# A change to a kernel

A Trainium2 kernel in Tile. Each change is traced through the code before it is run; then its result is given, and at the end why.

## The inputs

From the reference program:

~~~python
D_MODEL = 1024
BATCH = 1
SEQ = 512
DEPTH = 2
N_MIXERS = 4
RMS_EPS = 1e-6
LN_EPS = 1e-5
NEG_INF = -1e30
BIG = 1e9
D_FF = -(-8 * D_MODEL // (3 * 256)) * 256
CONV_WIDTH = 31
NSA_HEAD_DIM = 64
NSA_HEADS = D_MODEL // NSA_HEAD_DIM
NSA_KV_GROUPS = 4
NSA_CMP_BLOCK = 32
NSA_CMP_STRIDE = 16
NSA_SLC_BLOCK = 64
NSA_TOP_N = 16
NSA_LOCAL_BLOCKS = 2
NSA_WINDOW = 512
NSA_Q_CHUNK = 32
NSA_PROJ = NSA_HEADS * NSA_HEAD_DIM + 6 * NSA_KV_GROUPS * NSA_HEAD_DIM + 3 * NSA_HEADS
ROPE_THETA = 500000.0
ROPE_DIMS = NSA_HEAD_DIM // 4
S5_GROUP = 16
S5_STATE = 64
S5_N_GROUPS = D_MODEL // S5_GROUP
POOL_WINDOWS = (2, 4, 8, 16)
POOL_GROUP = D_MODEL // len(POOL_WINDOWS)
kernel_name = 'hybrid_conv_nsa_s5_pool_trunk'
~~~

The reference program's inputs, by name, type and shape:

~~~text
x: float32 [1, 512, 1024]
positions: int32 [512]
norm_mix: float32 [2, 1024]
norm_ffn: float32 [2, 1024]
ffn_w_in: float32 [2, 1024, 5632]
ffn_w_out: float32 [2, 2816, 1024]
conv_w_in: float32 [1, 1024, 2048]
conv_b_in: float32 [1, 2048]
conv_w_dw: float32 [1, 31, 1024]
conv_b_dw: float32 [1, 1024]
conv_ln_g: float32 [1, 1024]
conv_ln_b: float32 [1, 1024]
conv_w_out: float32 [1, 1024, 1024]
nsa_w_in: float32 [1, 1024, 2608]
nsa_q_gain: float32 [1, 64]
nsa_k_gain: float32 [1, 3, 64]
nsa_cmp_pos: float32 [1, 2, 32, 64]
nsa_cmp_w1: float32 [1, 2, 2048, 64]
nsa_cmp_b1: float32 [1, 2, 64]
nsa_cmp_w2: float32 [1, 2, 64, 64]
nsa_w_out: float32 [1, 1024, 1024]
s5_lam_re: float32 [0, 64, 64]
s5_lam_im: float32 [0, 64, 64]
s5_log_step: float32 [0, 64]
s5_b_re: float32 [0, 64, 64, 16]
s5_b_im: float32 [0, 64, 64, 16]
s5_c_re: float32 [0, 64, 16, 64]
s5_c_im: float32 [0, 64, 16, 64]
s5_d: float32 [0, 1024]
s5_w_glu: float32 [0, 1024, 2048]
s5_b_glu: float32 [0, 2048]
pool_w: float32 [0, 4, 256, 256]
pool_scale: float32 [0, 1024]
~~~

## The kernel

This version passes the check below. Parts that the changes do not touch are left out, as marked.

~~~python
import math
from contextlib import ExitStack
import numpy as np
import concourse.bass as bass
import concourse.tile as tile
from concourse import mybir
from concourse._compat import with_exitstack
F32 = mybir.dt.float32
F32R = mybir.dt.float32r
BF16 = mybir.dt.bfloat16
I32 = mybir.dt.int32
AF = mybir.ActivationFunctionType
ALU = mybir.AluOpType
AX = mybir.AxisListType
PSUM = bass.MemoryType.PSUM
P = 128
T = 512
D = 1024
NK = 8
FF = 2816
NF = 22
DH = 64
TAPS = 31
NCMP = 31
NEG = -1e30
RMS_EPS = 1e-6
LN_EPS = 1e-5
SCALE = DH ** -0.5
V_NM0, V_NF0, V_NM1, V_NF1 = 0, 8, 16, 24
V_BA, V_BG, V_BDW, V_LNG, V_LNB = 32, 40, 48, 56, 64
V_QG, V_KG, V_CB = 72, 73, 76
V_INVF, V_SGN, V_ISR, V_NISR = 78, 79, 80, 81
NVEC = 82
C_ID = 0
C_CADD = 128
C_CMUL = C_CADD + 256
NCST = C_CMUL + 128
N_MASK = 0
N_VM = 128
N_SEL = N_VM + 256
N_ST = N_SEL + 64
N_E = N_ST + 12
NNSA = N_E + 768
DVE_CONV = (0, 1)
PE_CONV = (2, 3, 4, 5, 6, 7)
LN_ORDER = (0, 1)
BAND_BUFS = 3
LOADED = 3
SPLIT = {7: 2}
EH = 2
TAPS_AT = {2: (2, 4), 3: (3, 5), 4: (3, 5), 5: (3, 5), 6: (7, 3, 3), 7: (4, 6, 3), 8: (4, 2)}
NLN = len(LN_ORDER)
PH_B = 48
NPH = PH_B + 8 * len(PE_CONV)
WARM0 = 10
WARMS = {"t": 8, "r": 9}
SUM_V = (0, 3)
QV_ORDER = (0, 1, 2, 3, 4, 5, 6, 7, 8, 9)
VW = (304, 256)
NSA_HOOKS = ("", "", "a", "b", "", "", "", "lc")
BESIDE = {
    2: {"b": "vc w"},
    3: {"b": "r0 r1 w"},
    4: {"b": "r2 w", 3: "m1 h1"},
    5: {"b": "r3 w i1 f0", 3: "s0123", 5: "y0 e0"},
    6: {"b": "r4 w f1", 4: "s45 ak", 5: "y1", 6: "e1", 7: "tk"},
    7: {"b": "ck w", 5: "bk r5"},
    8: {2: "n0 n1 mv w r6", 6: "N2 N3"},
    9: {"b": "x2 x3 d2 w r7", 4: "N4 N5 x4 x5"},
    10: {"b": "r8 w k2 d4", 2: "m0 h0", 4: "s6789 a0", 7: "t0"},
    11: {"b": "c0 w", 5: "b0 r9 i0"},
    12: {1: "q0 q1 w m0q r10", 5: "yc"},
    13: {1: "q2 q3 w r11 k4", 5: "p0", 6: "p1"},
}
# ... lines 75 to 81 stand in the diff
        "P3.1 P3.2  P3.3 P3.4  wd P3.5  w0 -  w1").split()
SQB = 4
Q2B = 4
FFN_H = ((1, 1), (3, 0))
NREG = 5
NST = NF - NREG
NB = 7
EARLY = 4
OPERAND_AT = {0: 0, 2: 1, 3: 2, 4: 3}
OUT_ORDER = [(m, b) for b in range(3) for m in range(2)] + [(m, b) for m in range(2, NK) for b in range(3)]
OUT_N = 256
EDGE = 24
APART = 16
def _two_pi_pieces():
    rest, out = 2.0 * math.pi, []
    for _ in range(4):
        e = math.floor(math.log2(rest))
        q = 2.0 ** (e - 4)
        piece = math.floor(rest / q) * q
        out.append(piece)
        rest -= piece
    out.append(float(np.float32(rest)))
    return out
class Ordered:
    def __init__(self, tc, eng, on):
        self.tc, self.eng, self.on = tc, eng, on
    def __getattr__(self, name):
        f = getattr(self.eng, name)
        def g(*a, **kw):
            z = f(*a, **kw)
            return self.tc.keep_in_program_order(z) if self.on[0] else z
        return g
class Engines:
    def __init__(self, tc, on):
        self.vector, self.scalar, self.tensor = (Ordered(tc, e, on) for e in (tc.nc.vector, tc.nc.scalar, tc.nc.tensor))
        self.gpsimd, self.sync = Ordered(tc, tc.nc.gpsimd, on), tc.nc.sync
@with_exitstack
def trunk(ctx: ExitStack, tc: tile.TileContext, A, out):
    order = [False]
    nc = Engines(tc, order)
    cst = ctx.enter_context(tc.tile_pool(name="cst", bufs=1))
    ctx.enter_context(tc.tile_pool(name="edge", bufs=1, side="right")).tile([P, EDGE], F32, name="edge")
    xp = ctx.enter_context(tc.tile_pool(name="xp", bufs=1))
    wp = ctx.enter_context(tc.tile_pool(name="wp", bufs=3))
    tp = ctx.enter_context(tc.tile_pool(name="tp", bufs=2))
    hx = [ExitStack()]
    hps = [hx[0].enter_context(tc.tile_pool(name="hp", bufs=1, reuse_waits="tile"))]
    cnt = [0]
    def nm(s):
        cnt[0] += 1
        return f"{s}_{cnt[0]}"
    units = []
    def add(name, i, cols):
        units.append((A[name][i], cols))
    for i in range(4):
        add("cw_s", i, 512)
    for i in range(14):
        add("cw_in", i, 1024)
    for i in range(4):
        add("cw_os", i, 1024)
    for i in range(4):
        add("cw_o", i, 1024)
    def add_ffn(l):
        for i in range(4):
            add("fw_s", l * 4 + i, 1024)
        n = 2 * (NREG - 2) + NST
        for i in range(n):
            add("fw_in", l * n + i, 1024)
        for m, b in OUT_ORDER:
            add("fw_o8", l * 16 + m * 2 + b, 1024) if b < 2 else add("fw_o6", l * 8 + m, 768)
    add_ffn(0)
    for i in range(4):
        add("nw_s", i, 1024)
    for i in range(4):
        add("nw_k", i, 1024)
    for z in QV_ORDER:
        if z < 8:
            add("nw_q", z, 1024)
        else:
            w = VW[z - 8]
# ... lines 162 to 231 left out
    cc = cst.tile([P, NCST], F32, name="cc")
    def load_tables():
        for t, n in ((cc, "cc"), (wdw, "wdw"), (ph, "ph")):
            nc.sync.dma_start(t, A[n])
    ident = cc[:, C_ID:C_ID + 128]
# ... lines 237 to 264 left out
    def warm(ps, n, behind=None):
        for _ in range(n):
            after(nc.tensor.matmul(ps.rearrange("p (a b) -> p a b", a=4), zb,
                                   zb[:, None, :].to_broadcast([P, 4, P]), start=True, stop=True), behind)
# ... lines 269 to 299 left out
    def norm_b(r, pool, tag):
        ps2 = pool.tile([P, T], F32, tag=tag, name=nm("rbc"))
        for t in range(4):
            held(nc.tensor.matmul(ps2[:, t * P:(t + 1) * P], r[:, t:t + 1].to_broadcast([P, P]), ident,
# ... lines 304 to 345 left out
    def conv_module():
        acc = new_acc()
        with ExitStack() as cx:
# ... lines 349 to 366 left out
            def make_band(j):
                t = cp.tile([P, 320, 16], F32, tag="bd", bufs=BAND_BUFS, name=f"bd{j}")
                for h in range(0, 320, 40):
                    pe(nc.gpsimd.tensor_tensor(
                        t[:, h:h + 40], i16[:, None, :].to_broadcast([P, 40, 16]),
                        wtab[:, j - LOADED, h:h + 40].unsqueeze(2).to_broadcast([P, 40, 16]), ALU.mult))
# ... lines 373 to 466 left out
            def conv_nb(i):
                j = PE_CONV.index(i)
                nb = cp.tile([P, 8, 64], F32, tag="c", bufs=2, name=f"nb{i}")
                pe(nc.gpsimd.tensor_tensor(
                    nb, ph[:, PH_B + 8 * j:PH_B + 8 * j + 8].unsqueeze(2).to_broadcast([P, 8, 64]),
                    sh["sp"][:, None, :].to_broadcast([P, 8, 64]), ALU.subtract))
# ... lines 473 to 523 left out
            def ln_tok():
# ... lines 525 to 531 left out
                nc.vector.tensor_reduce(st, ps[:, :, :, :, 0].rearrange("p t h e -> p e t h"), AX.X, ALU.add)
            def ln_rows():
                red = ct.tile([P, 64], F32, name="red", bufs=1)
                nc.vector.tensor_reduce(red, sh["G"].rearrange("p g t -> p t g"), AX.X, ALU.add)
# ... lines 536 to 550 left out
                for z, tag in ((rs, "pa"), (mr, "pst")):
                    pb = pa.tile([P, T], F32, tag=tag, name=nm("lnb"), bufs=1)
                    for b in range(4):
                        w = nc.tensor.matmul(by_phase(pb)[:, 2 * b:2 * b + 2], z[:, b:b + 1].to_broadcast([P, P]),
# ... lines 555 to 661 left out
    def ffn(acc, gnext, layer, between=None):
# ... lines 663 to 665 left out
        with ExitStack() as cx:
# ... lines 667 to 715 left out
                b11, b12, b21, b22 = (z[:, i * H:(i + 1) * H] for i in range(4))
                nc.vector.tensor_tensor(zt[:, :T].rearrange("p (a b) -> p a b", a=2),
                                        z[:, :T].rearrange("p (a b) -> p a b", a=2),
                                        z.rearrange("p (a b) -> p a b", a=2)[:, :, H:], ALU.subtract)
                nc.vector.tensor_tensor(zt[:, T:T + H], zt[:, :H], b22, ALU.add)
                nc.vector.tensor_tensor(zt[:, T + H:], b21, zt[:, T:T + H], ALU.subtract)
                h_ = sb.tile([P, NB * H], F32R, tag=f"bh{c}", name=nm("bh"))
                l_ = sb.tile([P, NB * H], F32R, tag=f"bl{c}", name=nm("bl"))
                nc.scalar.activation(h_[:, :H], b11, AF.Copy, scale=-1.0)
                nc.vector.scalar_tensor_tensor(l_[:, :H], b11, -1.0, h_[:, :H], ALU.mult, ALU.subtract)
                for d, e in ((slice(H, 3 * H), z[:, T:]), (slice(3 * H, NB * H), zt)):
                    nc.scalar.activation(h_[:, d], e, AF.Copy)
                    nc.vector.tensor_tensor(l_[:, d], e, h_[:, d], ALU.subtract)
                bh.append(h_)
                bl.append(l_)
            S, S2, raw, part = {}, {}, {}, {}
            def fw_x(n):
                return A["fw_x"][layer * NST + n]
            def s_load(n):
                if n < NST:
                    raw[n] = sw.tile([P, T], F32, tag="r22", bufs=2, name=nm("r22"))
                    nc.sync.dma_start(raw[n], fw_x(n)[:, :T])
            def s_pre(n):
                if n < NST:
                    S[n] = sw.tile([P, 2 * T], F32, tag="S", bufs=3, name=nm("S"))
                    pe(nc.gpsimd.dma_start(S[n], fw_x(n)[:, :2 * T]))
            def s_acc(n):
                if n < NST:
                    pe(nc.gpsimd.dma_start(S[n].rearrange("p (a b) -> p a b", a=2),
                                           fw_x(n)[:, None, 2 * T:].to_broadcast([P, 2, T]), accum_op=ALU.add))
            def s_add(n):
                if n < NST:
                    w = raws[u0 + n]
                    t = S2[n] = sw.tile([P, 2 * T], F32, tag="S2", name=nm("S2"))
                    pe(nc.gpsimd.tensor_tensor(t[:, :T], S[n][:, :T], w[:, :T], ALU.add))
                    pe(nc.gpsimd.tensor_tensor(t[:, T:], t[:, :T], w[:, T:2 * T], ALU.add))
            def s_part(n, key, *of):
                h_ = sw.tile([P, len(of) * T], F32R, tag=key + "h", name=nm("sh"))
                l_ = sw.tile([P, len(of) * T], F32R, tag=key + "l", name=nm("sl"))
                for i, z in enumerate(of):
                    c = slice(i * T, (i + 1) * T)
                    pe(nc.scalar.activation(h_[:, c], z, AF.Copy))
                    pe(nc.vector.tensor_tensor(l_[:, c], z, h_[:, c], ALU.subtract))
                part[n, key] = (h_, l_)
            def s_g1(n):
                if n < NST:
                    s_part(n, "ga", S[n][:, :T], S2[n][:, :T])
            def s_g2(n):
                s_part(n, "gb", S[n][:, T:], S2[n][:, T:])
            def product(ps, w, i, b, first, last):
                wh, wl = w
                for c in range(4):
                    k = slice(i * T + c * P, i * T + (c + 1) * P)
                    t = slice(b * H, (b + 1) * H)
                    for q, (p_, m_) in enumerate(((wh, bh), (wh, bl), (wl, bh))):
                        pe(nc.tensor.matmul(ps[:, :H], p_[:, k], m_[c][:, t], start=first and c == 0 and q == 0,
                                            stop=last and c == 3 and q == 2, skip_group_check=True))
            def copied(ps, tag):
                t = ft.tile([P, H], F32, tag=tag, name=nm(tag))
                pe(nc.scalar.activation(t, ps[:, :H], AF.Copy))
                return t
            def bank():
                return pm.tile([P, T], F32, tag="pm", name=nm("st"))
            def tail(q):
                product(q["a"], part[q["n"], "gc"], 0, 6, False, True)
                def post():
                    y, g = new_y(NREG + q["n"]), q["g"]
                    pe(nc.vector.tensor_tensor(y[:, :H], q["a"][:, :H], g[:, :H], ALU.mult))
                    pe(nc.vector.tensor_tensor(y[:, H:], q["t"], g[:, H:], ALU.mult))
                return post
            def finish(q):
                pe(nc.scalar.activation(q["g"], q["g"], AF.Silu))
                q["t"] = ft.tile([P, H], F32, tag="t22", name=nm("t22"))
                pe(nc.vector.tensor_tensor(q["t"], q["a"][:, :H], q["c5"], ALU.subtract))
            def pair(n, prev):
                q = dict(n=n, a=bank())
                last = n == NST - 1
                w1 = next_w(False)
                product(q["a"], w1, 0, 0, True, True)
                if prev:
# ... lines 796 to 804 stand in the diff
                post = tail(prev) if prev else None
                q["c5"] = copied(q["d"], "c5")
                if post:
                    post()
                w_hi(state["next"])
                w_lo()
                product(q["a"], part[n, "ga"], 1, 5, False, True)
                s_part(n, "gc", raw[n])
                b = bank()
                product(b, w1, 1, 1, True, True)
                c2 = copied(q["a"], "c2")
                s_g1(n + 1)
                if last:
                    product(q["a"], part[n, "gb"], 0, 4, False, True)
                product(q["d"], part[n, "gb"], 1, 2, False, True)
                g = q["g"] = ft.tile([P, T], F32, tag="g", name=nm("g"))
                pe(nc.vector.tensor_tensor(g[:, :H], b[:, :H], c1, ALU.subtract))
                if not last:
                    product(q["a"], part[n, "gb"], 0, 4, False, True)
                pe(nc.vector.tensor_tensor(g[:, H:], q["d"][:, :H], c2, ALU.subtract))
                return q
            act(0, pss[0], pss[1])
            act(1, pss[2], pss[3])
            u0 = state["next"] + 2 * (NREG - 2)
            for n in range(3):
                s_pre(n)
                s_load(n) if n < 2 else None
            for f in range(2, NREG):
                mids = []
                for z in range(2):
                    mids.append(proj_tile(pm, "pm"))
                    i = 2 * (f - 2) + z
                    if i in OPERAND_AT:
                        with tc.high_priority(offset=-120):
                            operand(OPERAND_AT[i])
                    if i < 2:
                        s_acc(i)
                    if i == 2 * (NREG - 2) - 2:
                        s_add(0)
                act(f, *mids)
            hx[0].close()
            hx[0] = ExitStack()
            hps[0] = hx[0].enter_context(tc.tile_pool(name="hp", bufs=1, reuse_waits="tile"))
            w_hi(state["next"])
            w_lo()
            s_g1(0)
            q = None
            for n in range(NST):
                q = pair(n, q)
            pss, w, ws = {0: bank()}, {0: next_w(False)}, {}
            def out_mm(m, fs):
                wh, wl = w[m]
                for f in fs:
                    c = slice(f % 8 * P, (f % 8 + 1) * P)
                    mm3(pss[m], wh[:, c], wl[:, c], ah[f], al[f], f == 0, f == NF - 1)
            def parts(*fs):
                for f in fs:
                    divide(f, fo)
            hold[0] = True
            out_mm(0, range(4))
            w_hi(state["next"])
            w_lo()
            finish(q)
            tail(q)()
            sx.close()
            fo = cx.enter_context(tc.tile_pool(name="fo", bufs=1, side="right", reuse_waits="tile"))
            parts(4, 5, 6, 7)
            pss[1] = bank()
            w[1] = next_w(False)
            out_mm(1, range(4))
            out_mm(0, range(4, 8))
            parts(8, 9, 10, 11)
            w_hi(state["next"])
            w_lo()
            out_mm(1, range(4, 8))
            parts(12, 13, 14, 15)
            w[0] = next_w(False)
            w_hi(state["next"])
            out_mm(0, range(8, 16))
            w_lo()
# ... lines 885 to 935 left out
    def nsa(acc, cosT, sinT, gnext):
# ... lines 937 to 944 left out
        def consts(p):
            z = qk.tile([P, T], F32, tag="q2", name="cn", bufs=Q2B)
            nc.sync.dma_start(z[:, :256], A["cn"][:, N_VM:N_VM + 256])
            ez = [qk.tile([64, T], F32, tag=t, name=nm("cne"), bufs=b) for t, b in (("q2", Q2B), ("sc", 1))]
# ... lines 949 to 970 left out
        def qk_rs(C, a, n):
# ... lines 972 to 977 left out
            def chain():
                b = p.tile([P, 4 * n], F32, tag="qb", name=nm("qb"))
                nc.vector.scalar_tensor_tensor(b.rearrange("p (t n) -> p t n", t=4),
                                               box["ms"].unsqueeze(2).to_broadcast([P, 4, n]), RMS_EPS, pt,
                                               ALU.mult, ALU.add)
                y = rsqrt(p, b, P, 4 * n, "qr")
                nc.vector.tensor_copy(y2[:, :, :, :n], y.rearrange("p (t n) -> p t n", t=4).unsqueeze(2)
                                      .to_broadcast([P, 4, 2, n]))
# ... lines 986 to 1005 left out
        qk = pool(qx, "qk", 1, side="right", reuse_waits="tile")
# ... lines 1007 to 1013 left out
        kr = [qk.tile([P, 16, 2, 32], F32, tag="S", name=f"kr{c}", bufs=3) for c in range(2)]
# ... lines 1015 to 1023 left out
        box = {}
# ... lines 1025 to 1041 left out
        def cmp_move(c):
            kb[c] = qk.tile([P, 8, 2, 66], F32, tag="S", name=f"kb{c}", bufs=3)
# ... lines 1044 to 1088 left out
        def k_move(c):
            k2s = []
            for par in range(2):
                hs = slice(par * 64, par * 64 + 64)
                k2 = qk.tile([P, T], F32, tag="q2", name=nm("k2"), bufs=Q2B)
# ... lines 1094 to 1129 left out
        def cmp_hid_b(c):
            hid, t = box["hid", c]
            nc.vector.tensor_scalar(t, t, 1.0, 0.5, ALU.add, ALU.mult)
            nc.vector.tensor_tensor(hid[:, :, :31], hid[:, :, :31], t, ALU.mult)
        def cmp_k():
            hid = box["hid", 0][0]
            for a in range(2):
                pk = p2.tile([P, DH], F32, tag="p2", name=nm("pk"))
                for par in range(2):
                    hs = slice(par * 64, par * 64 + 64)
                    nc.tensor.matmul(pk[hs, :32], w2[hs, 0, :], hid[hs, a, :], start=True, stop=True)
                kc = ap_.tile([P, 64], F32, name=f"kcb{a}")
                nc.gpsimd.memset(kc, 0.0)
                for par in range(2):
                    nc.vector.tensor_copy(kc[par * 64:par * 64 + 64, par * 32:par * 32 + 32],
                                          pk[par * 64:par * 64 + 64, :32])
                kcb.append(kc)
        def cmp_v1(a):
            h4 = box["h4", a] = kp.tile([P, 4, 32], F32, tag="h4", name=nm("h4"))
            nc.vector.tensor_copy(h4, box["hid", 1][0][:, a:a + 1, :].to_broadcast([P, 4, 32]))
        def cmp_v2(a):
            pks = box["pk", a] = [p2.tile([P, DH], F32, tag="p2", name=nm("pk")) for _ in range(2)]
            for par in range(2):
                hs = slice(par * 64, par * 64 + 64)
                nc.tensor.matmul(pks[par], box["h4", a][hs].rearrange("p r n -> p (r n)"), w2[hs, 1, :],
                                 start=True, stop=True)
        def cmp_v3(a):
            pks = box["pk", a]
            for jj in range(2):
                vm = kp.tile([P, P], F32, tag="vm", name=nm("vm"))
                for par in range(2):
                    b = jj * 128 + par * 64
                    nc.vector.tensor_tensor(vm[:, par * 64:par * 64 + 64], pks[par], C["z"][:, b:b + 64], ALU.mult)
                vch_ = ap_.tile([P, P], F32R, name=f"vch{a}{jj}")
                vcl_ = ap_.tile([P, P], F32R, name=f"vcl{a}{jj}")
                nc.scalar.activation(vch_, vm, AF.Copy)
                nc.vector.tensor_tensor(vcl_, vm, vch_, ALU.subtract)
                vcb[a, jj] = (vch_, vcl_)
        qst, pcT = {}, {}
        def pe(ins):
            return ins if order[0] else tc.keep_in_program_order(ins)
        def q_pair(p):
            a = p // 2
            sc = qk.tile([P, 4, 2, 64], F32, tag="sc", name=nm("sc"), bufs=1)
            def move(jj):
                q = oT[2 * p + jj]
                box["q2", jj] = []
                for par in range(2):
                    hs = slice(par * 64, par * 64 + 64)
                    q2 = qk.tile([P, T], F32, tag="q2", name=nm("q2"), bufs=Q2B)
                    for half in range(2):
                        nc.sync.dma_start(q2[half * 64:half * 64 + 64], q[hs])
                    box["q2", jj].append(q2)
            def stacks(jj):
                j = 2 * p + jj
                S2 = qk.tile([P, 1088], F32R, tag="S", name=nm("St"), bufs=3)
                for par in range(2):
                    ls = slice(64 - par * 64, 128 - par * 64)
                    q2 = box["q2", jj][par]
                    S = S2[:, par * T:par * T + T]
                    if p > 0 and par in STK_P:
                        nc.gpsimd.tensor_copy(S, q2)
                        nc.gpsimd.tensor_tensor(S[ls], q2[ls], S[ls], ALU.subtract)
                    else:
                        nc.scalar.activation(S, q2, AF.Copy)
                        behind(lambda S=S, q2=q2, ls=ls: nc.vector.tensor_tensor(S[ls], q2[ls], S[ls], ALU.subtract))
                    qst[j, par] = S
            def scores(jj):
                q = oT[2 * p + jj]
                ps = p2.tile([P, 4, 64], F32, tag="p2", name=nm("psc"))
                for t in range(4):
                    pe(nc.tensor.matmul(ps[:, t, :], q[:, t * P:(t + 1) * P], kcb[a], start=True, stop=True))
                nc.vector.scalar_tensor_tensor(
                    sc[:, :, jj, :], ps, -1.0,
                    cc[:, C_CADD:C_CADD + 256].rearrange("p (t n) -> p t n", t=4), ALU.mult, ALU.add)
            def soft_a():
                s3 = sc.rearrange("p t j (h n) -> p (t j h) n", h=2)
                m = qk.tile([P, 16 + APART], F32, tag="cm", name=nm("cm"), bufs=1)[:, :16]
                nc.vector.tensor_reduce(m, s3, AX.X, ALU.max)
                nc.vector.tensor_tensor(s3, s3, m.unsqueeze(2).to_broadcast([P, 16, 32]), ALU.subtract)
# ... lines 1210 to 1231 stand in the diff
                    pe(nc.tensor.transpose(pt[:, t * P:(t + 1) * P], sc[:, t].rearrange("p j n -> p (j n)"), ident))
                ph = q3[1].tile([P, T], F32R, tag="pch", name=nm("pch"))
                pl = q3[1].tile([P, T], F32R, tag="pcl", name=nm("pcl"))
                nc.scalar.activation(ph, pt, AF.Copy)
                behind(lambda: nc.vector.tensor_tensor(pl, pt, ph, ALU.subtract))
                pcT[p] = (ph, pl)
            if p == 0:
                return move, scores, stacks, soft_a, soft_b, soft_c, trans
            return [lambda: (move(0), scores(0)), lambda: (stacks(0), scores(1)), lambda: (move(1), soft_a()),
                    lambda: (stacks(1), soft_b()), soft_c, trans]
        extra, bcs = {}, {}
        def run(z):
            for f in z.split():
                extra[f]()
        def sums(name, cs, n):
            if ("sq", name) not in box:
                box["sq", name] = p2.tile([P, T], F32, tag="O", name=nm("psq"), bufs=1)
            ssq(box["sq", name], [c if name == "k" else (c - 6) % 4 for c in cs], [sqs[c] for c in cs], n)
        def norm_mm(e):
            y = "k" if e < 6 else (e - 6) // 4
            bcs[e] = qk_bcast(e if e < 6 else (e - 6) % 4, box["qy", y])
        def norm_x(e):
            if e < 2:
                nc.vector.tensor_tensor(to_cmp(0, e), seq16(raw[e]), seq16(bcs[e]), ALU.mult)
            else:
                nc.vector.tensor_tensor(raw[e], raw[e], bcs[e], ALU.mult)
        def v_cmp():
            for a in range(2):
                nc.vector.tensor_tensor(to_cmp(1, a), seq16(pss[2 + a]), seq16(R), ALU.mult)
            cmp_move(1)
        extra["vc"] = v_cmp
        extra["w"] = w_lo
        for e in range(14):
            extra[f"r{e}"] = lambda e=e: rope_2(e)
        for c in range(2):
            extra[f"m{c}"] = lambda c=c: cmp_mlp(c)
            extra[f"h{c}"] = lambda c=c: cmp_hid_a(c)
            extra[f"i{c}"] = lambda c=c: cmp_hid_b(c)
            extra[f"f{c}"] = lambda c=c: cmp_v1(c)
            extra[f"y{c}"] = lambda c=c: cmp_v2(c)
            extra[f"e{c}"] = lambda c=c: cmp_v3(c)
        extra["yc"] = cmp_k
        extra["mv"] = lambda: cmp_move(0)
        extra["s0123"] = lambda: sums("k", range(4), 6)
        extra["s45"] = lambda: sums("k", (4, 5), 6)
        extra["s6789"] = lambda: sums(0, range(6, 10), 4)
        extra["sABCD"] = lambda: sums(1, range(10, 14), 4)
        for i, (g, n, scale) in enumerate((("k", 12, 1.0), (0, 8, -SCALE), (1, 8, -SCALE))):
            extra[f"a{g}"] = lambda g=g: box.update({("qa", g): qk_sum(C, box["sq", g])})
            extra[f"t{g}"] = lambda g=g, n=n: box.update({("qc", g): qk_rs(C, box["qa", g], n)})
            extra[f"c{g}"] = lambda g=g: box.update({("qr", g): box["qc", g]()})
            extra[f"b{g}"] = lambda g=g, scale=scale: box.update({("qy", g): qk_bc(C, box["qr", g], scale)})
        for e in range(2):
            extra[f"n{e}"] = lambda e=e: (norm_mm(e), norm_x(e))
        for e in range(2, 6):
            extra[f"N{e}"] = lambda e=e: norm_mm(e)
            extra[f"x{e}"] = lambda e=e: norm_x(e)
            extra[f"d{e}"] = lambda e=e: k_move(e)
            extra[f"k{e}"] = lambda e=e: k_stack(e)
        for j in range(8):
            extra[(f"q{j}", f"n{j}")[j > 3]] = lambda e=j + 6: (norm_mm(e), norm_x(e))
        def first_pair():
            move, scores, stacks, soft_a, soft_b, soft_c, trans = q_pair(0)
            extra.update(p0=lambda: scores(0), p1=lambda: scores(1), st0=lambda: stacks(0), st1=lambda: stacks(1),
                         p2m=lambda: move(1), sa=soft_a, sb=soft_b, sc=soft_c, tr0=trans)
            move(0)
        extra["m0q"] = first_pair
        def evacuate(e, ps, hi=True):
            gain(e, ps)
            if hi:
                w_hi(state["next"] + 1)
            square(e, ps)
        for e in range(2, 14):
            f = BESIDE[e]
            order[0] = True
            if e == 2:
                evacuate(0, pss[0])
                evacuate(1, pss[1])
            else:
                evacuate(e - 1, ps)
            n = state["next"]
            wh, wl = next_w(False)
            ps = px.tile([P, T], F32, tag="px", name=nm("pp"))
            run(f.get("b", ""))
            for k in range(NK):
                if k in f:
                    run(f[k])
                c = slice(k * P, (k + 1) * P)
                mm3(ps, wh[:, c], wl[:, c], hh[k], hl[k], k == 0, k == NK - 1)
            if e == 2:
                rope_1(0)
                rope_1(1)
            else:
                rope_1(e - 1)
        nrt = dummy[:, 4:]
        nc.vector.tensor_scalar(nrt, rt, -1.0, None, ALU.mult)
        vf = {}
        gates = ap_.tile([P, 4, 48], F32, name="gates")
        def v_mm(wn, pst, k0, n, w, hooks):
            wh, wl = wn
            both = w > 256
            for t in range(4):
                run(hooks[t])
                for k in range(k0, k0 + n):
                    c = slice((k - k0) * w, (k - k0 + 1) * w)
                    tk = slice(t * P, (t + 1) * P)
                    st = k == 0 and (both or t % 2 == 0)
                    sp = k == NK - 1 and (both or t % 2 == 1)
                    for o, (l, r) in enumerate(((hh, wh), (hh, wl), (hl, wh))):
                        nc.tensor.matmul(pst[t], l[k][:, tk], r[:, c], start=st and o == 0, stop=sp and o == 2,
                                         skip_group_check=not both)
        def v_evac(hf, pst):
            br = 1 + hf
            z = vf[br] = ap_.tile([P, 4, 256], F32, tag="w1v", name=f"v{br}", bufs=2)
            for t in range(4):
                ps = pst[t]
                r1 = rt[:, t:t + 1]
                if t in EVAC_V[hf]:
                    nc.vector.tensor_scalar(z[:, t], ps[:, :256], r1, None, ALU.mult)
                else:
                    nc.scalar.activation(z[:, t], ps[:, :256], AF.Copy, scale=r1)
                if hf == 0:
                    nc.scalar.activation(gates[:, t], ps[:, 256:], AF.Copy, scale=nrt[:, t:t + 1])
        def v_half(hf, pst, *hooks):
            w = VW[hf]
            for i, (k0, n) in enumerate(((0, 3), (3, 3), (6, 2))):
                wn = next_w(False)
                if hf == 0 or i < 2:
                    w_hi(state["next"])
                v_mm(wn, pst, k0, n, w, hooks[i])
            v_evac(hf, pst)
        def sigm_a():
            g2 = gates.rearrange("p a b -> p (a b)")
            nc.vector.tensor_scalar(g2, g2, 80.0, None, ALU.min)
            nc.scalar.activation(g2, g2, AF.Exp)
        def sigm_b():
# ... lines 1368 to 1373 stand in the diff
        gain(13, ps)
        square(13, ps)
        rope_1(13)
        v_half(0, [pst[i] for i in V_BANK], *V_BESIDE[0])
        ppx.close()
        sx.close()
        ax = ExitStack()
        rw = dict(reuse_waits="tile")
        q3 = [pool(sx, "q3r", 2, side="right", **rw)]
        pS = [pool(ax, "apS", 2, space=PSUM, **rw)]
        pvx = ExitStack()
        pv = pool(pvx, "apv", 1, space=PSUM, **rw)
        def offs(t):
            return P * t * (t + 1) // 2
        def begin(j, par, br):
            U = dict(j=j, par=par, br=br)
            U["P"] = q3[(2 * j + br - 1) % 2].tile([P, 1280], F32, tag="Pm", name=nm("Pm"), bufs=2)
            U["mx"] = qk.tile([P, 4], F32, tag="mx", name=nm("mx"), bufs=4)
            U["sm"] = qk.tile([P, 4], F32, tag="sm", name=nm("sm"), bufs=4)
            return U
        n_s = [0]
        late = []
        def score(U, t):
            j, par, br = U["j"], U["par"], U["br"]
            g = 2 * (j // 4) + par
            stk, ks_, kl = qst[j, par], kst[br, g], klo[br, g]
            w = P * (t + 1)
            n = max(w, 256)
            tq = slice(t * P, (t + 1) * P)
            mx, sm = U["mx"][:, t:t + 1], U["sm"][:, t:t + 1]
            n_s[0] += 1
            ps = pS[len(pS) > 1 and n_s[0] % 3 == 2].tile([P, T], F32, tag="S", name=nm("S"))
            pe(nc.tensor.matmul(ps[:, :n], stk[:, tq], ks_[:, :n], start=True, stop=False))
            pe(nc.tensor.matmul(ps[:, :n], stk[:, tq], kl[:, :n], start=False, stop=True))
            Pt = U["P"][:, offs(t):offs(t) + w]
            nc.vector.tensor_tensor_reduce(Pt, ps[:, :w], mask[:, T - w:], 1.0, 3e38, ALU.add, ALU.min, mx)
            nc.scalar.activation(Pt, Pt, AF.Exp, bias=mx, scale=-1.0, accum_out=sm)
            if t % 2 == 0:
                late.append((U, t))
        def weigh_late():
            if late:
                weigh(*late.pop(0))
        def weigh(U, t):
            j, par, br = U["j"], U["par"], U["br"]
            a, r = divmod(j, 4)
            h = 4 * (2 * a + par) + r
            sm = U["sm"][:, t:t + 2]
            nc.vector.reciprocal(sm, sm)
            for k in (1, 0):
                w = P * (t + k + 1)
                Pt = U["P"][:, offs(t + k):offs(t + k) + w]
                nc.gpsimd.tensor_scalar(Pt, Pt, sm[:, k:k + 1], gates[:, t + k, br * 16 + h:br * 16 + h + 1],
                                        ALU.mult, ALU.mult)
        def flip(parts, tag, eng):
            pt = p2.tile([P, T], F32, tag="p2", name=nm("T"))
            t_ = box["q4"].tile([P, T], F32, tag=tag, name=nm("t"), bufs=2 if tag != "t2" else 1)
            c = 0
            for u, kc in parts:
                n = T - P * kc
                u[kc] = t_[:, c:c + n]
                for t in range(kc, 4):
                    o = offs(t) + P * kc
                    pe(nc.tensor.transpose(pt[:, c:c + P], u["P"][:, o:o + P], ident))
                    c += P
            if eng is nc.vector:
                eng.tensor_copy(t_, pt)
            else:
                eng.activation(t_, pt, AF.Copy)
        ob, outs = {}, []
        def values(Us):
            j, br = Us[0]["j"], Us[0]["br"]
            a = j // 4
            if br == 1:
                ob[j] = (p2, pO)[j % 2].tile([P, T], F32, tag="O", name=nm("O"), bufs=1)
                ph, pl = pcT[j // 2]
                ch, cl = vcb[a, j % 2]
                pe(nc.tensor.matmul(ob[j], ch, ph, start=True, stop=False))
                pe(nc.tensor.matmul(ob[j], ch, pl, start=False, stop=False))
                pe(nc.tensor.matmul(ob[j], cl, ph, start=False, stop=False))
            o = ob[j]
# ... lines 1454 to 1571 left out
def _constants():
# ... lines 1573 to 1585 left out
    for t in range(4):
# ... lines 1587 to 1589 left out
        c[:, C_CMUL + 32 * t:C_CMUL + 32 * t + 32] = ok
# ... lines 1591 to 1604 left out
def _layout(a):
# ... lines 1606 to 1631 left out
    o["cc"], o["cn"], o["i16"], o["ph"] = _constants()
# ... lines 1633 to 1710 left out
~~~

## The check

Each version is built for the chip and then run in the instruction-level simulator with its race detector on. The run must end, and the outputs must be finite and agree with the reference within bounds. A version can fail by a data race, a semaphore race, a deadlock, NaN or inf, wrong values, a read of memory that it has not written, or a refusal by the build. The simulator fills memory that was never written with NaN and refuses most reads of bytes that still belong to an earlier tile. Tile gives a tile its slot at its first write; tiles of one tag take their slots in the order in which the code first writes them, while other ready work may be reordered; a deadlock over slots is found when the kernel is built.

## Change 1, to the kernel above

~~~diff
--- before.py
+++ after.py
@@ -75,7 +75,7 @@
 V_BESIDE = (
     (("w r12", "st0", "p2m", "sABCD a1"), ("w sa sb", "t1", "r13 c1", ""), ("w", "", "", "")),
     (("ga", "w", "s0", "s1 b1"), ("", "s2 s3 w", "gb s4 l", "s5 st1"), ("s6 l", "s7 l", "sc cu", "")))
-EVAC_V = ((1, 3), (1, 3))
+EVAC_V = ((1, 3), ())
 V_BANK = (2, 3, 0, 1)
 STK_P = (0,)
 FILL = ("tr0 P1.0  P1.1 P1.2  P1.3 P1.4  - n4+P1.5+d3  k3+P2.0 n5  P2.1+d5 P2.2  P2.3 P2.4  k5 P2.5  n6 n7+P3.0  "
@@ -796,9 +796,9 @@
                     finish(prev)
                 s_g2(n)
                 s_acc(n + 2)
-                s_pre(n + 3)
                 s_add(n + 1)
                 s_load(n + 2)
+                s_pre(n + 3)
                 q["d"] = bank()
                 product(q["d"], part[n, "ga"], 0, 3, True, True)
                 c1 = copied(q["a"], "c1")
@@ -1210,22 +1210,18 @@
                 sf = sc.rearrange("p t j n -> p (t j n)")
                 behind(lambda: nc.scalar.activation(sf, sf, AF.Exp))
             def soft_b():
-                s5 = sc.rearrange("p t j (h n) -> p t (j h) n", h=2)
-                nc.gpsimd.tensor_tensor(
-                    s5, s5, cc[:, C_CMUL:C_CMUL + 128].rearrange("p (t n) -> p t n", t=4)
-                    .unsqueeze(2).to_broadcast([P, 4, 4, 32]), ALU.mult)
-            def soft_c():
                 s3 = sc.rearrange("p t j (h n) -> p (t j h) n", h=2)
-                l = qk.tile([P, 16], F32, tag="cl", name=nm("cl"), bufs=1)
+                l = box["cl"] = qk.tile([P, 16], F32, tag="cl", name=nm("cl"), bufs=1)
                 nc.vector.tensor_reduce(l, s3, AX.X, ALU.add)
-                nc.vector.tensor_scalar(l, l, 0.5, None, ALU.max)
                 nc.vector.reciprocal(l, l)
                 r0 = 2 * (p % 2)
                 gv = gates[:, :, 8 * a:8 * a + 8].rearrange("p t (h r) -> p t r h", h=2)[:, :, r0:r0 + 2, :]
                 lv = l.rearrange("p (t j h) -> p t j h", t=4, j=2)
                 nc.vector.tensor_tensor(lv, lv, gv, ALU.mult)
+            def soft_c():
+                s3 = sc.rearrange("p t j (h n) -> p (t j h) n", h=2)
                 nc.gpsimd.tensor_tensor(
-                    s3, s3, l.unsqueeze(2).to_broadcast([P, 16, 32]), ALU.mult)
+                    s3, s3, box["cl"].unsqueeze(2).to_broadcast([P, 16, 32]), ALU.mult)
             def trans():
                 pt = p2.tile([P, T], F32, tag="p2", name=nm("pct"))
                 for t in range(4):
@@ -1368,6 +1364,8 @@
             g2 = gates.rearrange("p a b -> p (a b)")
             nc.vector.tensor_scalar(g2, g2, 1.0, None, ALU.add)
             nc.vector.reciprocal(g2, g2)
+            some = cc[:, C_CMUL:C_CMUL + 128].rearrange("p (t n) -> p t n", t=4)[:, :, :1]
+            nc.vector.tensor_tensor(gates[:, :, :16], gates[:, :, :16], some.to_broadcast([P, 4, 16]), ALU.mult)
         extra["ga"] = sigm_a
         extra["gb"] = sigm_b
         pst = [px.tile([P, VW[0]], F32, tag="px", name=nm("pv")) for _ in range(4)]
~~~

### Trace

**Step 1. The hunks.**
- `EVAC_V = ((1, 3), ())`: the four copies of `v_evac(1)` from PSUM into tag `w1v` change engine.
- `pair`: `s_pre(n + 3)` (GpSimd DMA, tag `S`, 3 slots) moves behind `s_add(n + 1)` (tag `S2`) and `s_load(n + 2)` (tag `r22`, 2 slots).
- `soft_b`: the multiply by `C_CMUL` goes. The sum, the reciprocal and the product with `gates` arrive from `soft_c`, in tile `cl`, now also kept as `box["cl"]`. The `max` with 0.5 goes.
- `soft_c`: only the GpSimd multiply of `sc` by `box["cl"]` stays.
- `sigm_b`: `gates[:, :, :16]` is multiplied by `some`, column 0 of each 32-wide group of `C_CMUL`.

**Step 2. `EVAC_V`.** In `v_evac(1)`, `t in EVAC_V[hf]` is false for t = 0, 1, 2, 3. Each t takes `nc.scalar.activation(z[:, t], ps[:, :256], AF.Copy, scale=r1)`. The same form already serves t = 0 and 2. ScalarE may read PSUM, and `r1` is a `[P, 1]` scale. The output is F32 in SBUF. All of `z[:, 0]` to `z[:, 3]` is still written, and Tile derives the waits from the new engine. Nothing is lost here.

**Step 3. Slots of tag `S` in the FFN.** Before the loop, `s_pre` writes S[0], S[1], S[2], which fills the three slots. In `pair(0)`, S[3] needs the slot of S[0]. The readers of S[0] after its accumulate `s_acc(0)` are `s_add(0)`, `s_g1(0)` and `s_g2(0)`, and the last of these stands above `s_acc(n + 2)`. No reader of S[0] follows, so the later `s_pre(3)` finds every release already traced.

For n = 5 the same holds: S[8] takes the slot of S[5], whose last reader is `s_g2(5)`. At the end, NST = 22 - 5 = 17. `s_pre(n + 3)` does nothing from n = 14 on, and `s_add(17)` does nothing at n = 16.

**Step 4. Does the GpSimd order now close a cycle?** The new order is `s_acc(n+2)`, `s_add(n+1)`, `s_pre(n+3)`. `s_add(1)` in `pair(0)` reads S[1], whose accumulate `s_acc(1)` was issued before the loop, and it reads `raws[u0 + 1]`. S2[1] needs at worst the slot of S2[0], read by `s_g1(0)` and `s_g2(0)`, both earlier. None of these depends on S[3]. `s_acc(3)` comes in `pair(1)`, after `s_pre(3)` in `pair(0)`, and Tile puts the completion wait between the two DMAs.

`s_load(2)` must wait for `s_part(0, "gc", raw[0])`, which is later in the code. It sits on `nc.sync` without `pe`. `s_pre` is on the GpSimd queue and touches no `r22` tile, so the wait on sync does not hold it. `S[n+3]` is first read in `pair(n+2)` or later. This hunk stands.

**Step 5. Values without the mask multiply.** `soft_a` subtracts the maximum and takes Exp. If `C_CADD` holds -1e30 at hidden blocks, a row with one visible block gives exactly 0 there and a sum of at least 1. A row with none gives -1e30 everywhere, so the differences are 0, the exponentials 1 and the sum 32. The reciprocal stays finite, so the removed 0.5 floor is not missed.

Such a row must then be zeroed through its gate. `some` is the visibility of block 0, which ends first, so it is 0 only when no block is visible. The lines that fill `C_CADD` are left out; `c[:, C_CMUL + 32 * t:C_CMUL + 32 * t + 32] = ok` is printed, and its `ok` is not. Nothing printed contradicts the algebra.

**Step 6. Legality of the new operands.** `some` has shape `[P, 4, 1]`, broadcast to `[P, 4, 16]`. It and `gates` are F32 in SBUF and start at partition 0. The slice `:16` covers branch 0, in keeping with `br * 16 + h` in `weigh` for branches 1 and 2. `cl` is 16 wide, and `sc` reshaped to 16 groups of 32 matches it.

**Step 7. `cl` across the split.** `cl` has one slot. For pair p it is written in `soft_b` and last read in `soft_c`. For p > 0 the list is `(stacks(1), soft_b())`, `soft_c`, `trans`, in order. If pair 0's `sc` runs before pair 1's steps, then `box["cl"]` still names the right tile. `"sc cu"` stands in `V_BESIDE[1]`, and `"tr0"` opens `FILL`. This closes.

**Step 8. Who writes `gates` before the moved read?** `soft_b` now holds `gv = gates[:, :, 8 * a:8 * a + 8]...` and `nc.vector.tensor_tensor(lv, lv, gv, ALU.mult)`. The question is where pair 0's `soft_b` runs. `first_pair` registers it as `sb=soft_b`. `V_BESIDE[0]` is `(("w r12", "st0", "p2m", "sABCD a1"), ("w sa sb", "t1", "r13 c1", ""), ("w", "", "", ""))`.

By hand, `v_half(0, ...)` goes as follows:
- i = 0 (k0 = 0, n = 3): `v_mm` runs `w r12`, `st0`, `p2m`, `sABCD a1`.
- i = 1 (k0 = 3, n = 3): at t = 0, `run("w sa sb")`. Here `sb` reads `gates[:, :, 0:8]`, with a = 0 and r0 = 0.
- i = 2 (k0 = 6, n = 2): the last matmuls of the half.
- Only then does `v_evac(0, pst)` run, with `nc.scalar.activation(gates[:, t], ps[:, 256:], AF.Copy, scale=nrt[:, t:t + 1])`.

This is the first write of `gates`. The tile is created by `gates = ap_.tile([P, 4, 48], F32, name="gates")` just before, with no memset. The sigmoid comes later still: `ga` and `gb` stand in `V_BESIDE[1]`.

**Step 9. Can scheduling rescue it?** The dependencies follow the traced order. The read is traced first, so the later write of `gates` is at most held behind it, never placed before it as its producer. The gate logits depend on the matmuls of i = 2, which finish the accumulation groups. The old code read `gates` in `soft_c`, reached by `"sc"` in the last group of `V_BESIDE[1]`, after `"gb s4 l"`. That order is lost for pair 0 alone. Pairs 1 to 3 run after `v_half(0)` and would read finished gates.

**Step 10. Weighing.** The `EVAC_V` change, the moved prefetch, the dropped floor and the zeroed gates all hold on the printed lines. The moved product in `soft_b` reads `gates` for pair 0 before any instruction has written it, on every schedule. The bytes are unwritten or an earlier tile's. The forecast is a read of memory that was never written.

Verdict before the run: it reads memory that it has not written, or goes out of bounds (chance of passing: 3 in 100).

### Result

The version read memory that it had not written, or went out of bounds.

~~~text
RuntimeError: Attempt to read data for sbuf tensor gates_6569 (id: 892) accessed memory that's potentially conflicting with
  - al_107_2135 (line 688, id: 247)
~~~

## Trying a fix

Step 8 found this fault. `gates_6569` is the tile that `gv` reads in pair 0's `soft_b`, before `v_evac(0)` first writes it; its bytes still belong to `al_107_2135`. The repair must put that read behind `ga` and `gb`; `soft_c`, run as `sc`, stands there.

~~~diff
--- before.py
+++ after.py
@@ -1215,12 +1215,13 @@
                 nc.vector.tensor_reduce(l, s3, AX.X, ALU.add)
                 nc.vector.reciprocal(l, l)
+            def soft_c():
+                s3 = sc.rearrange("p t j (h n) -> p (t j h) n", h=2)
+                l = box["cl"]
                 r0 = 2 * (p % 2)
                 gv = gates[:, :, 8 * a:8 * a + 8].rearrange("p t (h r) -> p t r h", h=2)[:, :, r0:r0 + 2, :]
                 lv = l.rearrange("p (t j h) -> p t j h", t=4, j=2)
                 nc.vector.tensor_tensor(lv, lv, gv, ALU.mult)
-            def soft_c():
-                s3 = sc.rearrange("p t j (h n) -> p (t j h) n", h=2)
                 nc.gpsimd.tensor_tensor(
-                    s3, s3, box["cl"].unsqueeze(2).to_broadcast([P, 16, 32]), ALU.mult)
+                    s3, s3, l.unsqueeze(2).to_broadcast([P, 16, 32]), ALU.mult)
             def trans():
                 pt = p2.tile([P, T], F32, tag="p2", name=nm("pct"))
~~~

Pair 0 now reads `gates` in `sc`, after `v_evac(0)`, `ga` and `gb`, so the values are written and already masked by `some`. The sum and reciprocal stay in `soft_b`, and `cl` keeps its one slot until `soft_c`, with no added tile or space. The remaining risk is a fault that the first one hid: the left-out fill of `C_CADD` and `ok`, or the new engine order. A pass is likely. Chance of passing: 88 in 100.

The patched version passed the check.

The run confirms that the `gates` read was the fault and that it is gone; the patched version was not run on a chip. The patch cures it. It gives up one part of the change: the product of `l` with `gates` stands in `soft_c` again, ahead of the GpSimd multiply. If the steps of pairs 1 to 3 run after `gb`, which the printed lines do not settle, those pairs could have kept it in `soft_b`, at the price of a case for pair 0.

## Why change 1 failed

The deciding rule comes from the description of the check: most reads of bytes that still belong to an earlier tile are refused, and the read of `gates` in `soft_b` is one of them. Before the change, the product's place in `soft_c` protected pair 0, since `sc` is reached after the evacuation and both sigmoid hooks.

A chip would be harmed too (not run): `l` would be scaled by leftover bytes, and `soft_c` would multiply pair 0's probabilities by it. Semaphores cannot help, since no producer exists before the read.

The trace in hindsight. The forecast was right, by the right cause. Steps 8 and 9 decided it.

Step 1 is false in "the four copies of `v_evac(1)`" that "change engine": `EVAC_V[1]` was `(1, 3)`, so only the copies for t = 1 and 3 move from VectorE to ScalarE, as step 2 implies when it says that the ScalarE form already serves t = 0 and 2. The verdict on that hunk does not change.

Step 4 is false in "`S[n+3]` is first read in `pair(n+2)` or later": `s_acc(n+3)` runs in `pair(n+1)`, and the Trainium skill's page on DMA says an accumulate reads its destination. The verdict on that hunk does not change, as `s_pre(n+3)` stands in `pair(n)`.

Step 5 rested on the left-out lines that fill `C_CADD` and `ok`; steps 7 and 9 rested on where the steps of pairs 1 to 3 run, which is not printed. The patched version keeps the dropped floor, the dropped mask multiply with its replacement by `some`, the `EVAC_V` change and the moved `s_pre`. They passed the check together in the simulator, though no run tested one of them alone.

To carry over. When a read moves from one software-pipelined stage to an earlier one, place both stages in the hook table and check that the operand's first write, and the last update that the read needs, stand before the new position for the first trip, not just for later ones.
